# A change to a kernel

A Trainium2 kernel in raw Bass. Each change is traced through the code before it is run; then its result is given, and at the end why.

## The inputs

From the reference program:

~~~python
D_MODEL = 2048
BATCH = 1
SEQ = 256
DEPTH = 1
HEAD_DIM = 64
N_Q_HEADS = 16
N_KV_HEADS = 4
Q_PER_KV = N_Q_HEADS // N_KV_HEADS
ATTN_WIDTH = N_Q_HEADS * HEAD_DIM
KV_WIDTH = N_KV_HEADS * HEAD_DIM
WINDOW = 128
BLOCK = 128
NUM_BUCKETS = 32
MAX_EXACT = NUM_BUCKETS // 2
MAX_DISTANCE = 128
CONV_CHANNELS = D_MODEL // 2
CONV_WIDTH = 31
D_FF = ((8 * D_MODEL + 3 * 256 - 1) // (3 * 256)) * 256
EPS = 1e-6
IN_SIZES = [ATTN_WIDTH, KV_WIDTH, KV_WIDTH, CONV_CHANNELS, CONV_CHANNELS, D_MODEL, D_MODEL]
IN_WIDTH = sum(IN_SIZES)
IN_SPLITS = [int(s) for s in np.cumsum(IN_SIZES)[:-1]]
N_MOD = 6
kernel_name = "hybrid_swa_sink_conformer_conv_gated_block"
_drawn_inputs = setup_inputs
def setup_inputs(seed: int = 0) -> dict:
    key = jax.random.key(seed)
    ks = jax.random.split(key, 24)
    nrm = lambda k, shape, s: jax.random.normal(k, shape, jnp.float32) * s
    d = D_MODEL
    return {
        "x": nrm(ks[0], (BATCH, SEQ, d), 1.0),
        "c": nrm(ks[1], (BATCH, d), 1.0),
        "w_ada": nrm(ks[2], (DEPTH, d, N_MOD * d), 0.5 * d ** -0.5),
        "b_ada": nrm(ks[3], (DEPTH, N_MOD * d), 0.02),
        "norm_mix_g": 1.0 + nrm(ks[4], (DEPTH, d), 0.02),
        "w_in": nrm(ks[5], (DEPTH, d, IN_WIDTH), d ** -0.5),
        "q_norm_g": 1.0 + nrm(ks[6], (DEPTH, HEAD_DIM), 0.02),
        "k_norm_g": 1.0 + nrm(ks[7], (DEPTH, HEAD_DIM), 0.02),
        "attn_sinks": nrm(ks[8], (DEPTH, N_Q_HEADS), 0.5),
        "rel_bias": nrm(ks[9], (NUM_BUCKETS, N_Q_HEADS), 0.5),
        "w_attn_out": nrm(ks[10], (DEPTH, ATTN_WIDTH, d), ATTN_WIDTH ** -0.5),
        "conv_w": nrm(ks[11], (DEPTH, CONV_WIDTH, CONV_CHANNELS), CONV_WIDTH ** -0.5),
        "conv_b": nrm(ks[12], (DEPTH, CONV_CHANNELS), 0.02),
        "conv_ln_g": 1.0 + nrm(ks[13], (DEPTH, CONV_CHANNELS), 0.02),
        "conv_ln_b": nrm(ks[14], (DEPTH, CONV_CHANNELS), 0.02),
        "w_conv_out": nrm(ks[15], (DEPTH, CONV_CHANNELS, d), CONV_CHANNELS ** -0.5),
        "w_mix_out": nrm(ks[16], (DEPTH, d, d), d ** -0.5),
        "norm_ffn_g": 1.0 + nrm(ks[17], (DEPTH, d), 0.02),
        "w_ffn_in": nrm(ks[18], (DEPTH, d, 2 * D_FF), d ** -0.5),
        "w_ffn_out": nrm(ks[19], (DEPTH, D_FF, d), D_FF ** -0.5),
    }
def setup_inputs(seed=0):
    import zlib
    import numpy as np
    out = dict(_drawn_inputs(seed))
    spreads = {}
    factors = {'b_ada': 2.994,
     'norm_mix_g': 8.0,
     'q_norm_g': 8.0,
     'k_norm_g': 8.0,
     'attn_sinks': 139.947,
     'rel_bias': 3.959,
     'conv_b': 8.0,
     'conv_ln_g': 29.52,
     'conv_ln_b': 30.882,
     'norm_ffn_g': 8.0}
    for name, (base, spread) in spreads.items():
        noise = np.random.default_rng([zlib.crc32(name.encode()), seed]).standard_normal(out[name].shape)
        drawn = base * np.exp(spread * noise) if base else spread * noise
        out[name] = __import__('jax').numpy.asarray(drawn.astype(out[name].dtype))
    for name, factor in factors.items():
        out[name] = (out[name] * factor).astype(out[name].dtype)
    return out
~~~

## The kernel

This version passes the check below. Parts that the changes do not touch are left out, as marked.

~~~python
from contextlib import ExitStack
import concourse.bass as bass
from concourse import mybir
f32 = mybir.dt.float32
f32r = mybir.dt.float32r
ALU = mybir.AluOpType
ACT = mybir.ActivationFunctionType
P = 128
D = 2048
TOK = 256
HEAD = 64
HEADS = 16
KV = 4
CONV_W = 31
CONV_C = D // 2
DFF = 5632
EPS = 1e-6
MASKED = -1.0e30
COLS = 512
GT = COLS // P
UK = 2
KT = D // P
AT_T = HEADS * HEAD // P
CT_T = CONV_C // P
FT = DFF // P
RING = 4
LEAD = 3
U_D = KT // UK
U_H = AT_T // UK
U_F = FT // UK
Q0, K0, V0, CA0, CB0, GA0, GC0 = 0, 8, 10, 12, 20, 28, 44
Z_T = 60
N_PROJ = 7
N_GATE = 8
LEAD_ADA = 8
WIDE = 2 * COLS
U_PROJ = 0
U_GATE = U_PROJ + N_PROJ * U_D
U_MERGE = U_GATE + N_GATE * U_D
U_CONV = U_MERGE + 4 * U_H
U_MIX = U_CONV + 4 * U_H
U_FIN = U_MIX + 4 * U_D
U_FOUT = U_FIN + 11 * 2 * U_D
U_END = U_FOUT + 4 * U_F
T_PROJ = 0
T_GATE = T_PROJ + N_PROJ * GT
T_MERGE = T_GATE + N_GATE * GT
T_CONV = T_MERGE + 4 * GT
T_MIX = T_CONV + 4 * GT
T_FIN = T_MIX + 4 * GT
T_FOUT = T_FIN + 11 * 2 * GT
LEAD_U = LEAD_ADA // 2 * U_D
A_PROJ = LEAD_U
A_MERGE = A_PROJ + N_PROJ * U_D
A_CONV = A_MERGE + U_D
A_MIX = A_CONV + KT
A_FOUT = A_MIX + 3 * U_D
SMALL = 9
CLEARS = 6
TAPS = [4, 5, 4, 5, 5, 4, 4, 0]
class Steps:
    def __init__(self, eng, sem):
        self.eng, self.sem, self.n, self.round = eng, sem, 0, 0
    def step(self, ins):
        ins.then_inc(self.sem, 1)
        self.n += 1
    def wait(self, upto=None):
        self.eng.wait_ge(self.sem, self.round + (self.n if upto is None else upto))
    def each(self, rounds, per):
        at = self.n
        with self.eng.Fori(0, rounds) as i:
            self.round = i * per
            yield i
            assert self.n - at == per, f"{self.n - at} steps a round, not {per}"
        self.round = 0
        self.n = at + rounds * per
def hold(eng, sem, value, started):
    eng.wait_ge(started, 1)
    eng.wait_ge(sem, value)
def build(nc, x, w_ada, w_in, vectors, taps, q_norm_g, k_norm_g, attn_sinks, rel_bias, w_attn_out,
          w_conv_out, w_mix_out, w_ffn_in, w_ffn_out, squares, onehot, out):
    toeplitz = nc.dram_tensor("toeplitz_rows", (HEADS, 3 * P), f32, kind="Internal")
    with ExitStack() as ctx:
        base = 1152
        at = {"free": base}
        def place(name, shape, dt=f32, offset=None):
            size = 4
            for s in shape[1:]:
                size *= s
            if offset is None:
                offset = at["free"]
                at["free"] += (size + 31) // 32 * 32
            return nc.alloc_sbuf_tensor_at(name, shape, dt, offset=offset)
        def sem(name):
            return ctx.enter_context(nc.semaphore(name))
# ... lines 96 to 99 left out
        ada = [place(f"ada{s}", [P, UK, COLS]) for s in range(RING)]
# ... lines 101 to 105 left out
        ident, flip, swap, head_mean = (sq4[:, n, :] for n in range(4))
# ... lines 107 to 110 left out
        gain = place("gain", [P, KT])
# ... lines 112 to 119 left out
        qk_g = place("qk_gain", [P, 5])
# ... lines 121 to 126 left out
        stats = place("softmax_stats", [P, 5, 4])
        s_max, s_neg, s_den, s_sink, s_rec = (stats[:, n, :] for n in range(5))
# ... lines 129 to 132 left out
        wide_done = place("wide_acc_done", [P, WIDE], offset=uo)
        acc_done = wide_done[:, COLS:]
        eps = place("eps", [P, 1])
        zo = at["free"]
        z = place("z", [P, Z_T, TOK], offset=zo)
        attn = place("attn_split", [P, CB0 + CT_T, TOK], f32r, offset=zo)
        norm_in, norm_to = z[:, GA0:GA0 + 2, :], z[:, GA0 + 2:GA0 + 4, :]
        xn = place("xn", [P, KT, TOK], offset=zo + GA0 * TOK * 4)
        xtok = place("x_rows", [P, 2, D], offset=zo)
        bo = zo + Z_T * TOK * 4
        bias = place("bias", [P, HEADS, 2 * P], offset=bo)
        conv_sq = place("conv_sq", [P, CT_T, TOK], offset=bo)
        conv = place("conv_split", [P, CT_T, 2, TOK], f32r, offset=bo)
# ... lines 146 to 161 left out
        ps = [ctx.enter_context(nc.psum_tensor(f"ps{b}", [P, 512], f32)) for b in range(8)]
# ... lines 163 to 170 left out
        ada_here = [sem(f"ada_here{s}") for s in range(RING)]
        ada_free = sem("ada_free")
# ... lines 173 to 175 left out
        act_self, dve_self, pool_self = sem("act_self"), sem("dve_self"), sem("pool_self")
# ... lines 177 to 182 left out
        cleared = sem("cleared")
# ... lines 184 to 186 left out
        h_val, h_hi, h_ready = sem("h_val"), sem("h_hi"), sem("h_ready")
        z_out = sem("z_out")
        norm_sq, norm_ms, norm_root, k_ready = (
            sem("norm_sq"), sem("norm_ms"), sem("norm_root"), sem("k_ready"))
        swapped, k_padded, v_t, v_out, cb_sig = (
            sem("swapped"), sem("k_padded"), sem("v_t"), sem("v_out"), sem("cb_sig"))
        q_ready = sem("q_ready")
        now_ready, s_done, neg_ready, exp_ready, rec_ready, p_ready = (
            sem("now_ready"), sem("s_done"), sem("neg_ready"), sem("exp_ready"), sem("rec_ready"),
            sem("p_ready"))
        pt_done, pt_out, o_done, o_hi, o_out = (
            sem("pt_done"), sem("pt_out"), sem("o_done"), sem("o_hi"), sem("o_out"))
        conv_out, mean_sum, centered, csq_ready, var_sum, croot, cnorm, silu_ready, chi, conv_ready = (
# ... lines 200 to 208 left out
        def _(sp):
            def weights(u, w, row, col):
                number, slot = u
                sp.wait_ge(w_split, number + 1)
                sp.dma_start(raw[slot][:, :, :],
                             w[row:row + UK * P, bass.ds(col, COLS)].rearrange("(a p) n -> p a n", p=P)
                             ).then_inc(raw_here[slot], 16)
            def ada_unit(number, slot, row, col):
                sp.wait_ge(ada_free, number + 1)
                sp.dma_start(ada[slot][:, :, :],
                             w_ada[bass.ds(row, UK * P), bass.ds(col, COLS)].rearrange("(a p) n -> p a n", p=P)
                             ).then_inc(ada_here[slot], 16)
            sp.dma_start(rowsT[:, :], vectors).then_inc(c_here, 16)
            for half in range(2):
                with sp.Fori(0, 2) as n:
                    for k in range(U_D):
                        sp.wait_ge(ada_free, n * U_D + (half * LEAD_U // 2 + k + 1))
                        sp.dma_start(wide_ada[k % RING][:, :, :],
                                     w_ada[k * UK * P:(k + 1) * UK * P, bass.ds(n * D + half * WIDE, WIDE)]
                                     .rearrange("(a p) n -> p a n", p=P)).then_inc(ada_here[k % RING], 16)
            for k in range(LEAD):
                weights((U_PROJ + k, k), w_in, k * UK * P, 0)
            with sp.Fori(0, N_PROJ) as g:
                for k in range(U_D):
                    n = k + LEAD
                    weights((g * U_D + (U_PROJ + n), n % RING), w_in, n % U_D * UK * P, (g + n // U_D) * COLS)
                    if k == 0:
                        sp.wait_ge(ada_free, LEAD_U + RING)
                    ada_unit(g * U_D + (A_PROJ + k), k % RING, k * UK * P, g * COLS + LEAD_ADA * COLS)
            for k in range(LEAD, U_D):
# ... lines 239 to 241 left out
                    weights((g * U_D + (U_GATE + k), k % RING), w_in, k * UK * P, g * COLS + N_PROJ * COLS)
            for k in range(4 * U_H):
                weights((U_MERGE + k, k % RING), w_attn_out, k % U_H * UK * P, k // U_H * COLS)
                a = k - LEAD - 1
                if 0 <= a < U_D:
                    ada_unit(A_MERGE + a, a % RING, a * UK * P, 15 * COLS)
            with sp.Fori(0, 4) as g:
                for k in range(U_H):
                    weights((g * U_H + (U_CONV + k), k % RING), w_conv_out, k * UK * P, g * COLS)
                    sp.wait_ge(ada_free, g * 4 + (A_CONV + k + 1))
                    sp.dma_start(ada[k][:, 0, :],
                                 w_ada[bass.ds(g * (4 * P) + k * P, P), 16 * COLS:17 * COLS]
                                 ).then_inc(ada_here[k], 16)
            for k in range(LEAD):
                weights((U_MIX + k, k), w_mix_out, k * UK * P, 0)
            with sp.Fori(0, 3) as g:
                for k in range(U_D):
                    n = k + LEAD
                    weights((g * U_D + (U_MIX + n), n % RING), w_mix_out, n % U_D * UK * P, (g + n // U_D) * COLS)
                    ada_unit(g * U_D + (A_MIX + k), k % RING, k * UK * P, (g + 17) * COLS)
            for k in range(LEAD, U_D):
                weights((U_MIX + 3 * U_D + k, k % RING), w_mix_out, k * UK * P, 3 * COLS)
# ... lines 264 to 277 left out
            for g in range(4):
                sp.wait_ge(rows_ready, 2 * (g + 1))
                sp.dma_start(out[:, g * COLS:(g + 1) * COLS].rearrange("(b p) n -> p b n", p=P),
                             out_rows[g][:, :, :]).then_inc(stored, 16)
            sp.wait_ge(stored, 4 * 16)
        @block.gpsimd
        def _(pool):
            pool.memset(ones[:, :], 1.0).then_inc(cleared, 1)
            pool.memset(eps[:, :], EPS).then_inc(cleared, 1)
            pool.memset(table[:, :], MASKED).then_inc(cleared, 1)
            pool.memset(padded[:, :], 0.0).then_inc(cleared, 1)
            pool.memset(v_now[:, :, :], 0.0).then_inc(cleared, 1)
            pool.memset(kz[:, :, :, :], 0.0).then_inc(cleared, 1)
        @block.scalar
        def _(act):
            def split_high(number, slot, turn):
                act.wait_ge(raw_here[slot], turn)
                act.wait_ge(w_used, number + 1)
                act.activation(w_hi[slot][:, :, :], raw[slot][:, :, :], ACT.Copy).then_inc(hi_ready, 1)
            def ahead(first, k, i=0, per=0):
                n = first + k + LEAD
                if n < U_END:
                    split_high(i * per + n, n % RING, i * (per // RING * 16) + (n // RING + 1) * 16)
            def lows(tile, groups3, used):
                for t in range(GT):
                    if t < GT - 1:
                        act.wait_ge(tile_done, groups3 + (t + 1))
                    else:
                        act.wait_ge(w_used, used)
                    act.wait_ge(bank_free, tile + (t + 3))
                    act.activation(low[t % 2][:, :], ps[t][:, TOK:], ACT.Copy).then_inc(low_ready, 1)
# ... lines 309 to 312 left out
            for n, v in ((0, q_norm_g), (4, k_norm_g)):
                for h in range(2):
                    act.dma_start(qk_g[h * HEAD:(h + 1) * HEAD, n:n + 1], v).then_inc(small_here, 16)
            act.dma_start(sinks[:, :], attn_sinks.broadcast_to([P, HEADS])).then_inc(small_here, 16)
            for b in range(2):
                act.dma_start(xtok[:, b, :], x[b * P:(b + 1) * P, :]).then_inc(x_here, 16)
            act.wait_ge(c_here, 16)
            act.activation(c_col, c_col, ACT.Silu).then_inc(c_ready, 1)
            act.wait_ge(rows_t, 1)
            act.wait_ge(cleared, CLEARS)
            act.activation(table[:, P:2 * P], ps[6][0:HEADS, :P], ACT.Copy).then_inc(table_ready, 1)
            act.wait_ge(table_ready, 1)
            act.dma_start(toeplitz.ap(), table[:, :]).then_inc(table_stored, 16)
# ... lines 326 to 332 left out
            act.wait_ge(sum_ready, 1)
            act.wait_ge(cleared, CLEARS)
            act.activation(rstd[:, :], ps[4][:, :TOK], ACT.Sqrt, bias=eps[:, :], scale=1.0 / D
                           ).then_inc(root_ready, 1)
            for b in range(HEADS // 2):
                act.wait_ge(flipped, b + 1)
                act.activation(bias[:, 2 * b:2 * b + 2, :], ps[5 + b % 2][:, :], ACT.Copy).then_inc(bias_out, 1)
            def high_h(first, t, shift):
                act.wait_ge(h_val, first + t + 1)
                act.activation(hs[:, t, 0, :], xn[:, t, :], ACT.Identity, bias=mod[:, shift + t:shift + t + 1]
                               ).then_inc(h_hi, 1)
# ... lines 344 to 354 left out
            with act.Fori(0, N_PROJ - 2) as g:
                for k in range(U_D - 1):
                    ahead(U_PROJ + 2 * U_D, k, g, U_D)
                    if k == 0:
                        act.activation(norm_in, z[:, bass.ds(g * 2, 2), :], ACT.Square).then_inc(norm_sq, 1)
                    if k == 2:
                        hold(act, norm_ms, g + 1, cleared)
                        act.activation(norm_to, ps[4][:, :], ACT.Sqrt, bias=eps[:, :]).then_inc(norm_root, 1)
                lows(g * GT + (T_PROJ + 2 * GT), g * 3 + 6, g * U_D + (U_PROJ + 3 * U_D + RING))
                ahead(U_PROJ + 2 * U_D, U_D - 1, g, U_D)
            act.wait_ge(v_t, 1)
            act.activation(vt[:, :, :], ps[6][:, :], ACT.Copy).then_inc(v_out, 1)
            act.wait_ge(bank_free, T_GATE + GT)
            act.activation(z[:, CB0:CB0 + CT_T, :], z[:, CB0:CB0 + CT_T, :], ACT.Sigmoid).then_inc(cb_sig, 1)
            act.activation(s_rec, sinks[:, 0:4], ACT.Exp, scale=0.0).then_inc(cb_sig, 1)
            act.wait_ge(v_out, 1)
            act.wait_ge(q_ready, 5)
            with act.Fori(0, N_GATE // 2) as m:
                for h in range(2):
                    u = U_GATE + h * U_D
                    for k in range(U_D - 1):
                        ahead(u, k, m, 2 * U_D)
                        if k == 0:
                            act.activation(taps_now[:, :], conv_wT[:, m * 2 + h, :], ACT.Copy).then_inc(now_ready, 1)
                            act.activation(q_now[:, :], z[:, m * 2 + h, :], ACT.Copy).then_inc(now_ready, 1)
                            act.activation(sink_now[:, :], sinks[:, bass.ds(m * 4 + 2 * h, 2)], ACT.Copy
                                           ).then_inc(now_ready, 1)
                            act.activation(bias_now[:, :, :], bias[:, bass.ds(m * 4 + 2 * h, 2), :], ACT.Copy
                                           ).then_inc(now_ready, 1)
                            act.activation(v_now[:, :, HEAD:2 * HEAD], vt[:, :, bass.ds(m * HEAD, HEAD)],
                                           ACT.Copy).then_inc(now_ready, 1)
                        if k == 3:
                            act.wait_ge(neg_ready, m * 2 + (h + 1))
# ... lines 388 to 400 left out
                            ins.then_inc(p_ready, 1)
                        if k == 6:
                            act.wait_ge(pt_done, m * 2 + (h + 1))
                            for hd in range(2):
                                act.activation(probT[:, hd, :], ps[6 + hd][:, :3 * P], ACT.Copy
                                               ).then_inc(pt_out, 1)
                    hold(act, o_done, m * 2 + (h + 1), cleared)
                    act.activation(attn[:, m * 2 + h, :], ps[4][:, :TOK], ACT.Copy).then_inc(o_hi, 1)
                    lows(m * (2 * GT) + (T_GATE + h * GT), m * 6 + (T_GATE // GT + h) * 3,
                         m * (2 * U_D) + (u + U_D + RING))
                    ahead(u, U_D - 1, m, 2 * U_D)
            for k in range(4 * U_H):
                if k % U_H == U_H - 1:
# ... lines 414 to 433 left out
                if k in (10, 11):
                    for t in range((k - 10) * 4, (k - 9) * 4):
                        act.wait_ge(silu_ready, t + 1)
                        act.activation(conv[:, t, 0, :], z[:, CA0 + t, :], ACT.Copy).then_inc(chi, 1)
                if k >= 12:
                    gate = z[:, GC0 + (k - 12) * GT:GC0 + (k - 11) * GT, :]
                    act.activation(gate, gate, ACT.Sigmoid).then_inc(gate_sig, 1)
            def merged_high(i, at):
                for t in range(GT):
                    hold(act, m_val, i * GT + (at * GT + t + 1), cleared)
                    act.activation(hs[:, i * GT + (at * GT + t), 0, :], val[t][:, :], ACT.Copy).then_inc(m_hi, 1)
            def squares_of(i, at):
                for t in range(GT):
                    hold(act, x2_ready, i * GT + (at * GT + t + 1), cleared)
                    act.activation(val[t][:, :], xT[:, i * GT + (at * GT + t), :], ACT.Square).then_inc(x2_sq, 1)
            def group(u, tile, units, i, at, after=None):
                for k in range(units - 1):
                    ahead(u + at * units, k, i, units)
                    if k == 0 and after:
                        after(i, at - 1)
                lows(i * GT + (tile + at * GT), i * 3 + (tile // GT + at) * 3, i * units + (u + (at + 1) * units + RING))
                ahead(u + at * units, units - 1, i, units)
# ... lines 456 to 490 left out
            def rows(g):
                act.wait_ge(o_t, g + 1)
                for b in range(2):
                    act.activation(out_rows[g][:, b, :], ps[4 + b][:, :], ACT.Copy).then_inc(rows_ready, 1)
# ... lines 495 to 502 left out
        def _(dve):
            me = Steps(dve, dve_self)
            def split_low(number, slot):
                dve.wait_ge(hi_ready, number + 1)
                dve.tensor_tensor(w_lo[slot][:, :, :], raw[slot][:, :, :], w_hi[slot][:, :, :].bitcast(f32),
                                  ALU.subtract).then_inc(w_split, 1)
            def ahead(first, k, i=0, per=0):
                n = first + k + LEAD
                if n < U_END:
                    split_low(i * per + n, n % RING)
            def leave(tile, to):
                for t in range(GT):
                    dve.wait_ge(low_ready, tile + (t + 1))
                    dve.tensor_tensor(to(t), ps[t][:, :TOK], low[t % 2][:, :], ALU.add).then_inc(bank_free, 1)
            def ada_unit(first, k, i=0, per=U_D, slots=ada, acc=acc, done=acc_done):
                n = first + k
                dve.wait_ge(ada_here[n % RING], i * (per // RING * 16) + (n // RING + 1) * 16)
                for a in range(UK):
                    kt = UK * k + a
                    rows = slots[n % RING][:, a, :]
                    to = done if kt == KT - 1 else acc
                    if kt == 0:
                        dve.wait_ge(ada_free, i * per + (n + RING))
                        ins = dve.tensor_scalar(acc[:, :], rows, c_col[:, 0:1], None, ALU.mult)
                    else:
                        if a == 0:
                            dve.wait_ge(ada_free, i * per + (n + RING))
                        else:
                            me.wait()
                        ins = dve.scalar_tensor_tensor(out=to[:, :], in0=rows, scalar=c_col[:, kt:kt + 1],
                                                       in1=acc[:, :], op0=ALU.mult, op1=ALU.add)
                    if a == 0:
                        me.step(ins)
                    else:
                        ins.then_inc(ada_free, 1)
            def mod_out(count, col, tiles=GT):
                dve.wait_ge(mod_sum, count)
                me.step(dve.tensor_tensor(mod[:, bass.ds(col, tiles)], ps[7][:, 0:tiles],
                                          rowsT[:, bass.ds(col + 16, tiles)], ALU.add))
# ... lines 542 to 545 left out
            def h_value(first, t):
                dve.scalar_tensor_tensor(out=xn[:, t, :], in0=xT[:, t, :], scalar=gain[:, t:t + 1],
                                         in1=rstd[:, :], op0=ALU.mult, op1=ALU.mult).then_inc(h_val, 1)
            def h_split(first, t, shift):
                dve.wait_ge(h_val, first + t + 1)
                dve.wait_ge(h_hi, first + t + 1)
                dve.scalar_tensor_tensor(out=hs[:, t, 1, :], in0=xn[:, t, :],
                                         scalar=mod[:, shift + t:shift + t + 1],
                                         in1=hs[:, t, 0, :].bitcast(f32), op0=ALU.add, op1=ALU.subtract
                                         ).then_inc(h_ready, 1)
            def gains(half):
                now = slice(half * KT // 2, (half + 1) * KT // 2)
                me.wait()
                me.step(dve.scalar_tensor_tensor(out=gain[:, now], in0=mod[:, KT + now.start:KT + now.stop],
                                                 scalar=1.0, in1=g_mix[:, now], op0=ALU.add, op1=ALU.mult))
                me.wait()
            for g in range(4):
                for k in range(U_D):
# ... lines 564 to 582 left out
            me.step(dve.tensor_scalar(qk_g[:, 0:1], qk_g[:, 0:1], HEAD ** -0.5, None, ALU.mult))
            me.wait()
            me.step(dve.tensor_copy(qk_g[:, 1:4], qk_g[:, 0:1].broadcast_to([P, 3])))
            mod_out(4, KT + KT // 2, 2 * GT)
# ... lines 587 to 595 left out
            def proj(g, first, norms):
                for k in range(U_D):
                    if k == U_D - 1:
                        leave(g * GT + (T_PROJ + first * GT), lambda t: z[:, g * GT + (first * GT + t), :])
                    if k == 6:
                        mod_out(g + (first + LEAD_ADA // 2 + 1), g * GT + (first + LEAD_ADA - 1) * GT)
                    ahead(U_PROJ + first * U_D, k, g, U_D)
                    ada_unit(A_PROJ + first * U_D, k, g)
                    if norms and k == 3:
                        part = z[:, bass.ds(g * 2, 2), :]
                        dve.wait_ge(norm_root, g + 1)
                        me.step(dve.reciprocal(norm_to, norm_to))
                        me.wait()
                        dve.scalar_tensor_tensor(out=part, in0=part, scalar=qk_g[:, bass.ds(g, 1)], in1=norm_to,
                                                 op0=ALU.mult, op1=ALU.mult).then_inc(q_ready, 1)
            for g in me.each(2, U_D + 1):
                proj(g, 0, False)
            for g in me.each(N_PROJ - 2, U_D + 2):
                proj(g, 2, True)
            dve.wait_ge(swapped, 1)
            dve.wait_ge(q_ready, 5)
            sw = ps[5][:, :].rearrange("p (t n) -> p t n", n=TOK)
            dve.tensor_copy(kz[0:HEAD, 0, 0:KV:2, :], z[0:HEAD, K0:V0, :])
            dve.tensor_copy(kz[0:HEAD, 0, 1:KV:2, :], sw[0:HEAD, :, :])
            dve.tensor_copy(kz[HEAD:P, 1, 1:KV:2, :], z[HEAD:P, K0:V0, :])
            dve.tensor_copy(kz[HEAD:P, 1, 0:KV:2, :], sw[HEAD:P, :, :]).then_inc(k_padded, 1)
            mod_out(LEAD_ADA // 2 + N_PROJ + 1, (LEAD_ADA + N_PROJ - 1) * GT)
            dve.wait_ge(cb_sig, 2)
            per = 2 * (1 + CONV_W + 3 + 1)
            for m in me.each(N_GATE // 2, per):
                for h in range(2):
# ... lines 627 to 629 left out
                    for k in range(U_D):
                        if k == U_D - 1:
                            leave(m * (2 * GT) + (T_GATE + h * GT),
                                  lambda t: z[:, m * (2 * GT) + (GA0 + h * GT + t), :])
                            dve.wait_ge(o_hi, m * 2 + (h + 1))
                            dve.tensor_tensor(attn[:, m * 2 + (CB0 + h), :], ps[4][:, :TOK],
                                              attn[:, m * 2 + h, :].bitcast(f32), ALU.subtract).then_inc(o_out, 1)
                        ahead(u, k, m, 2 * U_D)
                        if k == 0:
                            me.step(dve.tensor_tensor(padded[:, CONV_W - 1:], z[:, m * 2 + (CA0 + h), :],
                                                      z[:, m * 2 + (CB0 + h), :], ALU.mult))
                            dve.wait_ge(now_ready, m * 10 + (5 * h + 5))
                        if k == 2:
                            dve.wait_ge(s_done, m * 2 + (h + 1))
# ... lines 644 to 651 left out
                            me.step(ins)
                            me.wait()
                            me.step(dve.tensor_scalar(s_neg, s_max, -1.0, None, ALU.mult))
                            me.wait()
                            dve.tensor_tensor(s_sink.rearrange("p (h b) -> p h b", b=2),
                                              s_neg.rearrange("p (h b) -> p h b", b=2),
                                              sink_now[:, :, None].broadcast_to([P, 2, 2]), ALU.add
                                              ).then_inc(neg_ready, 1)
                        if k == 4:
                            dve.wait_ge(exp_ready, m * 2 + (h + 1))
                            me.step(dve.tensor_tensor(s_den, s_den, s_sink, ALU.add))
                            me.wait()
                            dve.reciprocal(s_rec, s_den).then_inc(rec_ready, 1)
                        if k == 0:
                            glu = me.n
                            last = [glu, glu]
                        for tap in range(sum(TAPS[:k]), sum(TAPS[:k + 1])):
                            odd = tap % 2
                            now, of = padded[:, tap:tap + TOK], conv_acc[:, odd, :]
                            me.wait(last[odd])
                            if tap == 0:
                                ins = dve.tensor_scalar(of, now, taps_now[:, 0:1], taps_now[:, CONV_W:CONV_W + 1],
# ... lines 674 to 680 left out
                            last[odd] = me.n
                    me.wait()
                    dve.tensor_tensor(z[:, m * 2 + (CA0 + h), :], conv_acc[:, 0, :], conv_acc[:, 1, :], ALU.add
                                      ).then_inc(conv_out, 1)
            wide = z[:, CA0:CA0 + CT_T, :]
            def gated(g):
                dve.wait_ge(gate_sig, g + 1)
                for t in range(GT):
                    ga = z[:, GA0 + g * GT + t, :]
                    dve.wait_ge(bank_free, T_MERGE + g * GT + (t + 1 + GT))
                    me.step(dve.tensor_tensor(ga, val[t][:, :], ga, ALU.mult))
            for k in range(4 * U_H):
                if k % U_H == U_H - 1:
                    me.wait()
                    leave(T_MERGE + k // U_H * GT, lambda t: val[t][:, :])
                if k and k % U_H == 0:
# ... lines 697 to 702 left out
                if k == 2:
                    dve.wait_ge(mean_sum, 1)
                    me.step(dve.tensor_scalar(usum[:, :], ps[4][:, :TOK], 1.0 / CONV_C, None, ALU.mult))
                    me.wait()
                    dve.tensor_tensor(wide, wide, usum[:, None, :].broadcast_to([P, CT_T, TOK]), ALU.subtract
                                      ).then_inc(centered, 1)
# ... lines 709 to 723 left out
            def merged(i, at):
                for t in range(GT):
                    tile = i * GT + (at * GT + t)
                    dve.wait_ge(bank_free, tile + (T_CONV + 1 + GT))
                    me.step(dve.tensor_tensor(val[t][:, :], val[t][:, :], z[:, tile + GC0, :], ALU.mult))
                me.wait()
                for t in range(GT):
                    tile = i * GT + (at * GT + t)
                    dve.tensor_tensor(val[t][:, :], val[t][:, :], z[:, tile + GA0, :], ALU.add).then_inc(m_val, 1)
            def merged_low(i, at):
                for t in range(GT):
                    tile = i * GT + (at * GT + t)
                    dve.wait_ge(m_hi, tile + 1)
                    dve.tensor_tensor(hs[:, tile, 1, :], val[t][:, :], hs[:, tile, 0, :].bitcast(f32),
                                      ALU.subtract).then_inc(m_ready, 1)
# ... lines 739 to 761 left out
            def residual(i, at):
                for t in range(GT):
                    tile = i * GT + (at * GT + t)
                    xt = xT[:, tile, :]
                    dve.wait_ge(bank_free, tile + (T_MIX + 1 + GT))
                    dve.scalar_tensor_tensor(out=xt, in0=val[t][:, :], scalar=mod[:, bass.ds(tile + 2 * KT, 1)],
                                             in1=xt, op0=ALU.mult, op1=ALU.add).then_inc(x2_ready, 1)
            def sum_squares(i, at):
                for t in range(GT):
                    dve.wait_ge(x2_sq, i * GT + (at * GT + t + 1))
                    me.wait()
                    me.step(dve.tensor_tensor(usum[:, :], usum[:, :], val[t][:, :], ALU.add))
# ... lines 774 to 852 left out
        def _(pe):
            def unit(first, k, of, tile, moving, i=0, per=0, ready=None):
                n = first + k
                if ready:
                    pe.wait_ge(ready[0], ready[1] + UK * (k + 1))
                pe.wait_ge(w_split, i * per + (n + 1 + RING))
                for t in range(GT):
                    if k == 0:
                        pe.wait_ge(bank_free, tile + (t + 1))
                    for a in range(UK):
                        w = slice(t * P, (t + 1) * P)
                        both = moving(UK * k + a)
                        pe.matmul(ps[t][:, :], w_hi[n % RING][:, a, w], both, start=(k == 0 and a == 0), stop=False)
                        mm = pe.matmul(ps[t][:, :TOK], w_lo[n % RING][:, a, w], both[:, 0, :], start=False,
                                       stop=(k == of - 1 and a == UK - 1))
                    if k == of - 1 and t < GT - 1:
                        mm.then_inc(tile_done, 1)
                mm.then_inc(w_used, 1)
            def ada_sum(used, what, tiles=GT):
                pe.wait_ge(ada_free, used)
                for t in range(tiles):
                    mm = pe.matmul(ps[7][:, t:t + 1], what[:, t * P:(t + 1) * P], ones[:, 0:1], start=True, stop=True)
                mm.then_inc(mod_sum, 1)
            def h_tile(kt):
                return hs[:, kt, :, :]
            def attn_tile(kt):
                return attn[:, kt:kt + CB0 + 1:CB0, :]
            def conv_tile(kt):
                return conv[:, kt, :, :]
            def hid_tile(kt):
                return hid[:, kt, :, :]
            pe.wait_ge(small_here, SMALL * 16)
            pe.matmul(ps[6][0:HEADS, :P], rel[:, :], buckets[:, :], start=True, stop=True).then_inc(rows_t, 1)
            pe.wait_ge(x_here, 32)
            for b in range(KT // 2):
# ... lines 888 to 894 left out
                tr.then_inc(xt_done, 1)
            pe.wait_ge(cleared, CLEARS)
            for t in range(KT):
                if t % 2 == 0:
                    pe.wait_ge(xsq_ready, t // 2 + 1)
                mm = pe.matmul(ps[4][:, :TOK], ones[:, :], xsq[:, t, :], start=(t == 0), stop=(t == KT - 1))
            mm.then_inc(sum_ready, 1)
            pe.wait_ge(bias_here, 16)
            for b in range(HEADS // 2):
# ... lines 904 to 909 left out
            def proj(g, first, norms):
                for k in range(U_D):
                    if k == 5:
                        ada_sum(g * U_D + (A_PROJ + first * U_D + RING), acc_done)
                    if norms and k == 1:
                        pe.wait_ge(norm_sq, g + 1)
                        pe.matmul(ps[4][:, :], head_mean, norm_in, start=True, stop=True).then_inc(norm_ms, 1)
                    unit(U_PROJ + first * U_D, k, U_D, g * GT + (T_PROJ + first * GT), h_tile, g, U_D,
                         (h_ready, 0) if first == 0 else None)
            with pe.Fori(0, 2) as g:
                proj(g, 0, False)
            with pe.Fori(0, N_PROJ - 2) as g:
                proj(g, 2, True)
            for b in range(2):
                for t in range(2):
                    tr = pe.transpose(ps[6][:, (2 * b + t) * P:(2 * b + t + 1) * P], z[:, V0 + t, b * P:(b + 1) * P],
                                      ident)
            tr.then_inc(v_t, 1)
            pe.wait_ge(q_ready, 5)
            pe.matmul(ps[5][:, :], swap, z[:, K0:V0, :], start=True, stop=True).then_inc(swapped, 1)
            ada_sum(A_MERGE + RING, acc_done)
            with pe.Fori(0, N_GATE // 2) as m:
                for h in range(2):
                    n = m * 2 + (h + 1)
                    u, tile = U_GATE + h * U_D, m * (2 * GT) + (T_GATE + h * GT)
                    for k in range(U_D):
                        if k == 1:
# ... lines 937 to 939 left out
                            for hd in range(2):
                                pe.matmul(ps[4 + hd][:, 0:P], q_now[:, 0:P], kz[:, hd, m, 0:P], start=True, stop=True)
                                mm = pe.matmul(ps[4 + hd][:, P:3 * P], q_now[:, P:2 * P], kz[:, hd, m, :], start=True,
                                               stop=True)
                            mm.then_inc(s_done, 1)
                        if k == 6:
                            pe.wait_ge(p_ready, n)
# ... lines 947 to 951 left out
                        if k == 7:
                            pe.wait_ge(pt_out, n * 2)
                            for b, parts in enumerate((((0, 0),), ((1, 0), (2, 1)))):
                                last = (1, parts[-1])
                                for hd in range(2):
                                    for c, keys in parts:
                                        v = v_now[:, keys, HEAD:3 * HEAD] if hd == 0 else v_now[:, keys, 0:2 * HEAD]
                                        mm = pe.matmul(ps[4][:, b * P:(b + 1) * P], v, probT[:, hd, c * P:(c + 1) * P],
                                                       start=(hd == 0 and (c, keys) == parts[0]),
                                                       stop=((hd, (c, keys)) == last))
                            mm.then_inc(o_done, 1)
                        unit(u, k, U_D, tile, h_tile, m, 2 * U_D)
            for k in range(4 * U_H):
                if k == 2:
                    pe.wait_ge(conv_out, CT_T)
                    pe.wait_ge(o_out, HEADS // 2 + 1)
                    for t in range(CT_T):
                        mm = pe.matmul(ps[4][:, :TOK], ones[:, :], z[:, CA0 + t, :], start=(t == 0),
                                       stop=(t == CT_T - 1))
                    mm.then_inc(mean_sum, 1)
                if k == 6:
                    pe.wait_ge(csq_ready, 1)
# ... lines 974 to 985 left out
            def mix(g):
                for k in range(U_D):
                    if k == 2:
                        ada_sum(g * U_D + (A_MIX + RING), acc_done)
                    unit(U_MIX, k, U_D, g * GT + T_MIX, h_tile, g, U_D, (m_ready, 0))
# ... lines 991 to 999 left out
            def to_rows(n):
                pe.wait_ge(o_val, n)
                for b in range(2):
                    for t in range(GT):
                        tr = pe.transpose(ps[4 + b][:, t * P:(t + 1) * P], out_t[:, t, b * P:(b + 1) * P], ident)
                tr.then_inc(o_t, 1)
# ... lines 1006 to 1015 left out
def kernel(x, c, w_ada, b_ada, norm_mix_g, w_in, q_norm_g, k_norm_g, attn_sinks, rel_bias, w_attn_out,
# ... lines 1017 to 1045 left out
    args = {name: nc.dram_tensor(f"in_{name}", a.shape, mybir.dt.from_np(a.dtype), kind="ExternalInput").ap()
            for name, a in arrays.items()}
    out = nc.dram_tensor("out", (TOK, D), f32, kind="ExternalOutput").ap()
# ... lines 1049 to 1052 left out
~~~

## The check

Each version is built for the chip and then run in the instruction-level simulator with its race detector on. The run must end, and the outputs must be finite and agree with the reference within bounds. A version can fail by a data race, a semaphore race, a deadlock, NaN or inf, wrong values, a read of memory that it has not written, or a refusal by the build. The simulator fills memory that was never written with NaN and refuses most reads of bytes that still belong to an earlier tile. The race detector takes semaphore waits and drains, with what follows from them, as order. Queue order serves between TensorE's matmuls and transposes, except in the row-tile case below; on another engine it does not order a compute instruction's write after an earlier compute instruction's read, whatever the distance. It also counts as data races, when nothing orders them, two engines on one PSUM bank and 32-partition quadrant, reads included; two matmuls from different row tiles of one tiling mode into one bank and quadrant; and two Pool instructions in which different Q7 cores both read or both write the same 16 partitions, the cores being counted from each operand's start partition. A wait on an engine's compute instruction covers its earlier compute instructions. Most reads of SBUF or PSUM bytes last written under another tensor's name are refused, padding included.

## Change 1, to the kernel above

~~~diff
--- before.py
+++ after.py
@@ -136,7 +136,9 @@
         zo = at["free"]
         z = place("z", [P, Z_T, TOK], offset=zo)
         attn = place("attn_split", [P, CB0 + CT_T, TOK], f32r, offset=zo)
-        norm_in, norm_to = z[:, GA0:GA0 + 2, :], z[:, GA0 + 2:GA0 + 4, :]
+        norm_in = z[:, GA0:GA0 + 2, :]
+        rms_rows = z[:, GA0 + 2:GA0 + 4, :].rearrange("p t n -> p (t n)")
+        rms = stats[:, 0:2, :]
         xn = place("xn", [P, KT, TOK], offset=zo + GA0 * TOK * 4)
         xtok = place("x_rows", [P, 2, D], offset=zo)
         bo = zo + Z_T * TOK * 4
@@ -190,7 +192,8 @@
             sem("norm_sq"), sem("norm_ms"), sem("norm_root"), sem("k_ready"))
         swapped, k_padded, v_t, v_out, cb_sig = (
             sem("swapped"), sem("k_padded"), sem("v_t"), sem("v_out"), sem("cb_sig"))
-        q_ready = sem("q_ready")
+        q_ready, norm_rec, norm_wide = sem("q_ready"), sem("norm_rec"), sem("norm_wide")
+        norm_rows = sem("norm_rows")
         now_ready, s_done, neg_ready, exp_ready, rec_ready, p_ready = (
             sem("now_ready"), sem("s_done"), sem("neg_ready"), sem("exp_ready"), sem("rec_ready"),
             sem("p_ready"))
@@ -245,15 +248,22 @@
                 a = k - LEAD - 1
                 if 0 <= a < U_D:
                     ada_unit(A_MERGE + a, a % RING, a * UK * P, 15 * COLS)
-            with sp.Fori(0, 4) as g:
+            def late_ada(g, k):
+                sp.wait_ge(ada_free, g * 4 + (A_CONV + k + 1))
+                sp.dma_start(ada[k][:, 0, :], w_ada[bass.ds((g * 4 + k) * P, P), 16 * COLS:17 * COLS]
+                             ).then_inc(ada_here[k], 16)
+            for k in range(LEAD):
+                weights((U_CONV + k, k), w_conv_out, k * UK * P, 0)
+            with sp.Fori(0, 3) as g:
                 for k in range(U_H):
-                    weights((g * U_H + (U_CONV + k), k % RING), w_conv_out, k * UK * P, g * COLS)
-                    sp.wait_ge(ada_free, g * 4 + (A_CONV + k + 1))
-                    sp.dma_start(ada[k][:, 0, :],
-                                 w_ada[bass.ds(g * (4 * P) + k * P, P), 16 * COLS:17 * COLS]
-                                 ).then_inc(ada_here[k], 16)
+                    n = k + LEAD
+                    weights((g * U_H + (U_CONV + n), n % RING), w_conv_out, n % U_H * UK * P, (g + n // U_H) * COLS)
+                    late_ada(g, k)
+            weights((U_CONV + 3 * U_H + LEAD, LEAD), w_conv_out, LEAD * UK * P, 3 * COLS)
+            late_ada(3, 0)
             for k in range(LEAD):
                 weights((U_MIX + k, k), w_mix_out, k * UK * P, 0)
+                late_ada(3, k + 1)
             with sp.Fori(0, 3) as g:
                 for k in range(U_D):
                     n = k + LEAD
@@ -359,7 +369,13 @@
                         act.activation(norm_in, z[:, bass.ds(g * 2, 2), :], ACT.Square).then_inc(norm_sq, 1)
                     if k == 2:
                         hold(act, norm_ms, g + 1, cleared)
-                        act.activation(norm_to, ps[4][:, :], ACT.Sqrt, bias=eps[:, :]).then_inc(norm_root, 1)
+                        act.activation(rms, ps[4][:, 0:8].rearrange("p (n h) -> p n h", h=4), ACT.Sqrt,
+                                       bias=eps[:, :]).then_inc(norm_root, 1)
+                    if k == 4:
+                        hold(act, norm_rec, g + 1, cleared)
+                        act.activation(rms_rows.rearrange("p (n e) -> p n e", e=HEAD),
+                                       rms.rearrange("p t n -> p (t n)")[:, :, None].broadcast_to([P, 8, HEAD]),
+                                       ACT.Copy).then_inc(norm_rows, 1)
                 lows(g * GT + (T_PROJ + 2 * GT), g * 3 + 6, g * U_D + (U_PROJ + 3 * U_D + RING))
                 ahead(U_PROJ + 2 * U_D, U_D - 1, g, U_D)
             act.wait_ge(v_t, 1)
@@ -368,12 +384,13 @@
             act.activation(z[:, CB0:CB0 + CT_T, :], z[:, CB0:CB0 + CT_T, :], ACT.Sigmoid).then_inc(cb_sig, 1)
             act.activation(s_rec, sinks[:, 0:4], ACT.Exp, scale=0.0).then_inc(cb_sig, 1)
             act.wait_ge(v_out, 1)
-            act.wait_ge(q_ready, 5)
+            act.wait_ge(q_ready, 1)
             with act.Fori(0, N_GATE // 2) as m:
                 for h in range(2):
                     u = U_GATE + h * U_D
                     for k in range(U_D - 1):
-                        ahead(u, k, m, 2 * U_D)
+                        if k not in (0, 3, 5, 6):
+                            ahead(u, k, m, 2 * U_D)
                         if k == 0:
                             act.activation(taps_now[:, :], conv_wT[:, m * 2 + h, :], ACT.Copy).then_inc(now_ready, 1)
                             act.activation(q_now[:, :], z[:, m * 2 + h, :], ACT.Copy).then_inc(now_ready, 1)
@@ -404,6 +421,8 @@
                             for hd in range(2):
                                 act.activation(probT[:, hd, :], ps[6 + hd][:, :3 * P], ACT.Copy
                                                ).then_inc(pt_out, 1)
+                        if k in (0, 3, 5, 6):
+                            ahead(u, k, m, 2 * U_D)
                     hold(act, o_done, m * 2 + (h + 1), cleared)
                     act.activation(attn[:, m * 2 + h, :], ps[4][:, :TOK], ACT.Copy).then_inc(o_hi, 1)
                     lows(m * (2 * GT) + (T_GATE + h * GT), m * 6 + (T_GATE // GT + h) * 3,
@@ -602,18 +621,21 @@
                     ahead(U_PROJ + first * U_D, k, g, U_D)
                     ada_unit(A_PROJ + first * U_D, k, g)
                     if norms and k == 3:
+                        dve.wait_ge(norm_root, g + 1)
+                        dve.reciprocal(rms, rms).then_inc(norm_rec, 1)
+                    if norms and k == 6:
                         part = z[:, bass.ds(g * 2, 2), :]
-                        dve.wait_ge(norm_root, g + 1)
-                        me.step(dve.reciprocal(norm_to, norm_to))
-                        me.wait()
-                        dve.scalar_tensor_tensor(out=part, in0=part, scalar=qk_g[:, bass.ds(g, 1)], in1=norm_to,
-                                                 op0=ALU.mult, op1=ALU.mult).then_inc(q_ready, 1)
+                        dve.wait_ge(norm_wide, g + 1)
+                        me.step(dve.scalar_tensor_tensor(
+                            out=part, in0=part, scalar=qk_g[:, bass.ds(g, 1)],
+                            in1=ps[4][:, :].rearrange("p (t n) -> p t n", n=TOK), op0=ALU.mult, op1=ALU.mult))
             for g in me.each(2, U_D + 1):
                 proj(g, 0, False)
             for g in me.each(N_PROJ - 2, U_D + 2):
                 proj(g, 2, True)
+            me.wait()
+            dve.memset(gain[:, 0:1], 0.0).then_inc(q_ready, 1)
             dve.wait_ge(swapped, 1)
-            dve.wait_ge(q_ready, 5)
             sw = ps[5][:, :].rearrange("p (t n) -> p t n", n=TOK)
             dve.tensor_copy(kz[0:HEAD, 0, 0:KV:2, :], z[0:HEAD, K0:V0, :])
             dve.tensor_copy(kz[0:HEAD, 0, 1:KV:2, :], sw[0:HEAD, :, :])
@@ -634,7 +656,8 @@
                             dve.wait_ge(o_hi, m * 2 + (h + 1))
                             dve.tensor_tensor(attn[:, m * 2 + (CB0 + h), :], ps[4][:, :TOK],
                                               attn[:, m * 2 + h, :].bitcast(f32), ALU.subtract).then_inc(o_out, 1)
-                        ahead(u, k, m, 2 * U_D)
+                        if k not in (2, 4):
+                            ahead(u, k, m, 2 * U_D)
                         if k == 0:
                             me.step(dve.tensor_tensor(padded[:, CONV_W - 1:], z[:, m * 2 + (CA0 + h), :],
                                                       z[:, m * 2 + (CB0 + h), :], ALU.mult))
@@ -662,6 +685,8 @@
                             me.step(dve.tensor_tensor(s_den, s_den, s_sink, ALU.add))
                             me.wait()
                             dve.reciprocal(s_rec, s_den).then_inc(rec_ready, 1)
+                        if k in (2, 4):
+                            ahead(u, k, m, 2 * U_D)
                         if k == 0:
                             glu = me.n
                             last = [glu, glu]
@@ -913,7 +938,18 @@
                         ada_sum(g * U_D + (A_PROJ + first * U_D + RING), acc_done)
                     if norms and k == 1:
                         pe.wait_ge(norm_sq, g + 1)
-                        pe.matmul(ps[4][:, :], head_mean, norm_in, start=True, stop=True).then_inc(norm_ms, 1)
+                        for t in range(2):
+                            for b in range(2):
+                                mm = pe.matmul(ps[4][:, 4 * t + 2 * b:4 * t + 2 * b + 2], norm_in[:, t, b * P:(b + 1) * P],
+                                               head_mean[:, 0:P:HEAD], start=True, stop=True)
+                        mm.then_inc(norm_ms, 1)
+                    if norms and k == 5:
+                        pe.wait_ge(norm_rows, g + 1)
+                        for t in range(2):
+                            for b in range(2):
+                                c = (2 * t + b) * P
+                                mm = pe.matmul(ps[4][:, c:c + P], rms_rows[:, c:c + P], ident, start=True, stop=True)
+                        mm.then_inc(norm_wide, 1)
                     unit(U_PROJ + first * U_D, k, U_D, g * GT + (T_PROJ + first * GT), h_tile, g, U_D,
                          (h_ready, 0) if first == 0 else None)
             with pe.Fori(0, 2) as g:
@@ -925,7 +961,7 @@
                     tr = pe.transpose(ps[6][:, (2 * b + t) * P:(2 * b + t + 1) * P], z[:, V0 + t, b * P:(b + 1) * P],
                                       ident)
             tr.then_inc(v_t, 1)
-            pe.wait_ge(q_ready, 5)
+            pe.wait_ge(q_ready, 1)
             pe.matmul(ps[5][:, :], swap, z[:, K0:V0, :], start=True, stop=True).then_inc(swapped, 1)
             ada_sum(A_MERGE + RING, acc_done)
             with pe.Fori(0, N_GATE // 2) as m:
~~~

### Trace

1. Hunks in order.
   - `norm_to` goes. `rms_rows` is a flat 512-column view of z tiles GA0+2, GA0+3; `rms` is `stats[:, 0:2, :]`, [P,2,4].
   - Semaphores `norm_rec`, `norm_wide` and `norm_rows` are added.
   - SP conv stage: weights run LEAD=3 units ahead, and `late_ada` is interleaved (slots 0..3, `ada_free`, `ada_here`).
   - ACT projection: Sqrt of `ps[4][:, 0:8]` into `rms`; at k==4 a broadcast copy into `rms_rows`.
   - ACT: the `q_ready` wait becomes 1. In the gate loop `ahead` moves behind the k 0, 3, 5, 6 work.
   - DVE projection: reciprocal of `rms` at k==3, multiply from `ps[4]` at k==6. After the loop come `me.wait()` and a memset of `gain[:, 0:1]` that raises `q_ready`.
   - DVE gate loop: `ahead` moves behind the k 2, 4 work.
   - PE: four two-column matmuls at k==1, four identity matmuls at k==5, and `q_ready` 1.

2. Layout of the norm. Is each rms value sent to its own head and token? The k==1 matmul has K=128 channels, M=128 tokens and N=2 (`head_mean[:, 0:P:HEAD]`, columns 0 and 64). t=0,b=0 fills columns 0:2; t=1,b=1 fills 6:8. So flat index n=2(2t+b)+head, and (n h) with h=4 keeps that order in `rms`. The copy spreads n over columns 64n..64n+63. At k==5 for t=1,b=0, c=256 holds n=4 (channels 0..63) and n=5 (64..127). `rms_rows[:, 256:384].T @ ident` gives [channel, token] in columns 256:384, which under (t n), n=256, is t=1, tokens 0..127. Correct. `head_mean` served as stationary operand before; a head-block mean matrix is symmetric, so its columns serve equally.

3. Operand legality. The DVE multiply has one PSUM input and one SBUF input; the ACT copy reads a step-0 SBUF view; all matmul outputs stay within bank 4. Every matmul has `start=True`, which by the Trainium skill's PSUM page clears bits but not data, so earlier columns survive. All 512 columns are written before DVE reads them.

4. Bank 4 inside a round. PE writes 0:8 and ACT reads after `norm_ms`; DVE reciprocal follows `norm_root`, ACT copy follows `norm_rec`, and PE writes 0:512 only after `norm_rows`. DVE reads after `norm_wide`. One chain, with no overlap.

5. Bank 4 across rounds. Can PE in round g+1 write while DVE still reads at k==6 of round g? The read raises only `dve_self`. PE's unit k=0 waits `bank_free, tile + (t+1)` up to tile+4. The counts imply four initial credits, so that value means all four leaves of round g. Those leaves are issued at k==7, behind the k==6 multiply, and a wait on them covers it. The k==1 matmul comes after that unit. After round 4, PE waits `q_ready` 1, raised behind `me.wait()` over all steps. Closed.

6. Reuse of `rms` and `rms_rows`. ACT rewrites `rms` in round g+1 after `norm_ms`; PE sent that after waiting on `norm_rows` of round g, so ACT's own earlier read is complete. ACT rewrites `rms_rows` after `norm_rec` of g+1, which DVE issues after waiting on `norm_wide` of g, hence after PE's reads. The z name is kept for those bytes. `s_max` later overwrites `stats` behind `s_done`, downstream of all this.

7. Step totals: `me.each(N_PROJ - 2, U_D + 2)` needs 10. Eight `ada_unit` steps, one `mod_out`, one multiply: 10. The reciprocal is no longer a step. The semaphore waits reach g+1 = 1, 3, 5 in rounds 0, 2, 4, one increment per round for each new semaphore.

8. Does the longer chain form a cycle? ACT k==4 `ahead` needs PE unit 3; PE waits for `norm_rows` only after unit 4. DVE k==3 needs ACT's `ahead` 3, ahead of ACT k==4. DVE k==6 needs ACT's `ahead` 6, which needs PE unit 5, whose split was made at DVE k==2. `norm_wide` is issued before unit 5. No cycle.

9. `q_ready` as one event. All three former waits on 5 are changed or removed. `me.wait()` after the loop covers 5×10 steps plus earlier ones, including the K tiles 8, 9 scaled by `qk_g` column 4, so the DVE kz copies are ordered. The memset of `gain[:, 0:1]`: its h_value readers were waited through `h_val` in `h_split`; the projection no longer needs `gain`, and the FFN gains must be formed afresh from other modulation values. That code is left out.

10. SP conv weights. The prologue gives units 0,1,2. g=0: 3..6; g=1: 7..10; g=2: 11..14; then 15, slot 3, row 768, column 3*COLS. For n=4, g=0: row 0, column COLS, slot 0. All sixteen appear once. `late_ada` rows (4g+k)*128 run 0..15: loop 0..11, then 12, then 13..15 beside the mix prologue. Increment order per slot is unchanged.

11. Can SP block? `late_ada(g,k)` now follows weight 4g+k+3, which needs split 4g+k-1. DVE makes that split three units before its own index, so consuming late tile (g,k) in conv group g cannot precede it. The last, (3,3), needs split 14, made at index 11. `conv_group` is partly left out; the exact place of consumption is unseen.

12. ACT gate reorder. The k==0 copies lose the preceding `w_used` wait of `ahead` 0. In the prior group's `lows`, the last `w_used` wait covers all its units, and `bank_free` tile+6 covers two leaves, which DVE issues at k==7 after all 31 taps (TAPS[7]=0). `v_now` readers are covered by `o_done`. In the first trip `q_ready`, `v_out` and `bank_free` T_GATE+GT stand in front.

13. Gate-loop cycles. PE k=1 gives `s_done`; DVE k=2 gives `neg_ready`, then waits for ACT's `ahead` 2, already issued. ACT k=3 gives exp, then `ahead` 3; DVE k=3 takes it, and k=4 gives `rec_ready` before its `ahead` 4. ACT k=5 gives `p_ready`; PE k=6 needs unit 5, split at DVE k=2. ACT k=6 takes `pt_done`, then `ahead` 6. Each wait points backward.

14. Weighing: no fault followed from a printed line. The riskiest new access is DVE's read of bank 4 at k==6 against the next round's two-column matmuls; PE's `bank_free` wait at unit k==0 closes it. Residual doubt lies in the unseen place where the late ada tiles are consumed and in unseen placements around `stats`. The forecast is a pass.

Verdict before the run: it passes the check (chance of passing: 84 in 100).

### Result

The version passed the check.

## Why change 1 passed

A near version failed with a data race:

~~~text
RaceCondition: Single-core race (core 0)
WRITE(softmax_stats_94) without proper synchronization with prior op WRITE(softmax_stats_94) which is Activation instruction #161, but this WRITE is only synchronized with Activation instructions through #158.
Prior Instruction I-1782 : ACT Activation out=[dt.float32@softmax_stats_94_set+16:[[20, 128], [1, 4]]] in=[dt.float32@sinks_88_set:[[16, 128], [1, 4]], 0, 0, 0] func=ActivationFunctionType.Exp  update:S[cb_sig]++1
Current Instruction I-3849 : DVE Memset wait:S[dve_self]>=109 out=[dt.float32@softmax_stats_94_set+16:[[20, 128], [1, 4]]] mode=Const constant=0  update:S[q_ready]++1
~~~

From that version to this one:

~~~diff
--- before.py
+++ after.py
@@ -635,5 +635,5 @@
                 proj(g, 2, True)
             me.wait()
-            dve.memset(s_rec, 0.0).then_inc(q_ready, 1)
+            dve.memset(gain[:, 0:1], 0.0).then_inc(q_ready, 1)
             dve.wait_ge(swapped, 1)
             sw = ps[5][:, :].rearrange("p (t n) -> p t n", n=TOK)
~~~

The most fragile place is the single `q_ready` event that replaces five. Its carrier must finish after every q/k multiply and touch bytes that no other engine is using.

`me.wait()` gives the first property: the message shows it as `wait:S[dve_self]>=109`.

The near version put the event on `dve.memset(s_rec, 0.0)`. ACT writes those bytes in `act.activation(s_rec, sinks[:, 0:4], ACT.Exp, scale=0.0)`, both at `softmax_stats` offset +16. That Exp stands before ACT's `q_ready` wait. Its `bank_free, T_GATE + GT` wait is met by the last projection leaves, and DVE issues the memset with no wait on `cb_sig`. So neither write is ordered after the other, as the message reports for I-1782 and I-3849.

This version writes `gain[:, 0:1]`. The printed readers are the DVE `h_value` instructions, whose completion `h_split` awaits through `h_val`. No printed ACT instruction writes `gain`.

The rule, from the stated check and the message, is that writes by two engines to one place need a semaphore path. The Trainium skill likewise says the engines run in parallel unless a semaphore stands between them.

The bank 4 chain also holds: `norm_ms`, `norm_root`, `norm_rec`, `norm_rows`, `norm_wide`, then `bank_free` before the next round.

On a chip. No chip run of this version is shown, and a pass in the simulator leaves that open.

The trace in hindsight. The forecast was right. Step 9 decided it: it took up the memset's target, found the `gain` readers ordered through `h_val`, and tied the event to `me.wait()`. It did not compare that target with ACT's early `s_rec` write, the near version's fault. Step 5 closed bank 4 between rounds, recounted as four leaves plus four initial credits.

Step 9 on the later FFN gains, step 11 on where late ada tiles are consumed, and step 13 on the exp and `p_ready` instructions rest partly on left-out lines. The pass settles those doubts for the simulator only.

To carry over. When several completion increments are replaced by one carried on a dummy write, check both that its increment covers all the work it announces and that no read or write of its target bytes, by its own or another engine, is left unordered against it.
